# A change to a kernel

A Trainium2 kernel in raw Bass. Each change is traced through the code before it is run; then its result is given, and at the end why.

## The inputs

From the reference program:

~~~python
D_MODEL = 1024
BATCH = 1
SEQ = 512
DEPTH = 1
PLE_DIM = 256
ATTN_HEADS = 8
ATTN_KV_HEADS = 2
ATTN_HEAD_DIM = 64
ATTN_GROUPS = ATTN_HEADS // ATTN_KV_HEADS
WINDOW = 128
ATTN_BLOCK = 128
ROPE_THETA = 10000.0
DN_HEADS = 4
DN_HEAD_DIM = 128
DN_CONV = 4
DN_CHUNK = 64
D_FF = 4 * D_MODEL
EPS = 1e-6
ATTN_Q = ATTN_HEADS * ATTN_HEAD_DIM
ATTN_KV = ATTN_KV_HEADS * ATTN_HEAD_DIM
DN_W = DN_HEADS * DN_HEAD_DIM
MIX_WIDTH = ATTN_Q + DN_W
SPLIT_SIZES = (ATTN_Q, ATTN_KV, ATTN_KV, DN_W, DN_W, DN_W, DN_W, DN_HEADS, DN_HEADS)
D_IN = sum(SPLIT_SIZES)
CONV_CH = 3 * DN_W
RET_HEADS = 4
RET_DK = 128
RET_DV = 256
RET_CHUNK = 128
DIFF_HEADS = 4
DIFF_DK = 128
DIFF_DV = 256
Q_BLOCK = 128
N_GROUPS = 4
EXPERTS_PER_GROUP = 8
N_EXPERTS = 32
TOP_K = 2
D_EXPERT = 512
MOE_BLOCK = 128
RET_QK = 512
RET_V = 1024
DIFF_QK = 1024
DIFF_V = 1024
IN_OFFSETS = (512, 1024, 2048, 3072, 4096, 5120, 6144, 7168)
D_IN_2 = 8192
_drawn_inputs = setup_inputs
def setup_inputs(seed=0):
    out = dict(first_inputs(seed))
    for name, value in second_inputs(seed + 1).items():
        if name != "x":
            out[name + "_2"] = value
    return out
def setup_inputs(seed=0):
    import zlib
    import numpy as np
    out = dict(_drawn_inputs(seed))
    spreads = {}
    factors = {'sinks': 4.029,
     'norm_ple': 12.241,
     'lam_k2_2': 2.759,
     'diff_norm_2': 3.633,
     'b_router_expert_2': 3.697,
     'norm_final_2': 8.466,
     'b_router_group_2': 3.398}
    for name, (base, spread) in spreads.items():
        noise = np.random.default_rng([zlib.crc32(name.encode()), seed]).standard_normal(out[name].shape)
        drawn = base * np.exp(spread * noise) if base else spread * noise
        out[name] = __import__('jax').numpy.asarray(drawn.astype(out[name].dtype))
    for name, factor in factors.items():
        out[name] = (out[name] * factor).astype(out[name].dtype)
    return out
~~~

## The kernel

This version passes the check below. Parts that the changes do not touch are left out, as marked.

~~~python
from contextlib import ExitStack
import numpy as np
import concourse.bass as bass
from concourse import mybir
F32 = mybir.dt.float32
F32R = mybir.dt.float32r
I32 = mybir.dt.int32
ALU = mybir.AluOpType
ACT = mybir.ActivationFunctionType
AX = mybir.AxisListType.X
P = 128
D = 1024
T = 512
KT = D // P
TT = T // P
# ... lines 16 to 86 left out
def build(nc, IN, out):
    ctx = ExitStack()
    with ctx:
# ... lines 90 to 140 left out
        ps = ctx.enter_context(nc.psum_tensor("ps", [P, 8, T], F32))
# ... lines 142 to 389 left out
        def scale_tiles(dve, gain, shift=None, halfway=None, early_low=None):
            at = 8 * n_split[0]
            n_split[0] += 1
            def low(k):
                dve.wait_ge(nrm_hi, at + k + 1)
                hi = xhi[:, k, :].bitcast(F32)
                if shift is None:
                    ins = nc.vector.tensor_tensor(xlo[:, k, :], norm_x[:, k % 2, :], hi, ALU.subtract)
                else:
                    ins = nc.vector.scalar_tensor_tensor(xlo[:, k, :], norm_x[:, k % 2, :], shift[:, k:k + 1], hi,
                                                         ALU.add, ALU.subtract)
                ins.then_inc(x_ready, 1)
            for k in range(KT):
# ... lines 403 to 408 left out
                if early_low is not None and k < 3:
                    early_low(k)
                    low(k)
                elif k >= 1 and not (early_low is not None and k == 3):
                    low(k - 1)
            low(KT - 1)
# ... lines 415 to 670 left out
        def rotary_dve(dve, u, x, first):
            low, high = slice(0, P // 2), slice(P // 2, P)
            for m in range(4):
# ... lines 674 to 678 left out
                nc.vector.tensor_tensor(rot_s[low, n % 2, :], bank(u, m)[high], sin2[high], ALU.mult).then_inc(rot_mul, 1)
                nc.vector.tensor_tensor(rot_s[high, n % 2, :], bank(u, m)[low], sin2[low], ALU.mult).then_inc(lin_free[side(u)], 1)
# ... lines 681 to 697 left out
        with phase() as block:
# ... lines 699 to 1144 left out
            def _(act):
# ... lines 1146 to 1229 left out
                def high(i):
                    act.wait_ge(out_turn, i + 1)
                    nc.scalar.activation(att_slot(xhi, i), att_turned(i), ACT.Copy).then_inc(att_hi, 1)
                for i in range(1, len(AU)):
# ... lines 1234 to 1239 left out
                    high(i - 1)
                high(len(AU) - 1)
# ... lines 1242 to 1383 left out
            def _(dve):
# ... lines 1385 to 1505 left out
                def low(i):
                    dve.wait_ge(att_hi, i + 1)
                    nc.vector.tensor_tensor(att_slot(xlo, i), att_turned(i), att_slot(xhi, i).bitcast(F32),
                                            ALU.subtract).then_inc(att_lo, 1)
# ... lines 1510 to 1516 left out
                for i in range(2, len(AU)):
                    shifted(i)
                    if i >= 3:
                        low(i - 3)
# ... lines 1521 to 1524 left out
                low(len(AU) - 3)
# ... lines 1526 to 1529 left out
                low(len(AU) - 2)
# ... lines 1531 to 1535 left out
                for c in range(TT):
                    if c >= 1:
                        diffs(c)
                    if c == 0:
                        low(len(AU) - 1)
# ... lines 1541 to 1857 left out
        both = place("both", o_d + 768, [P, TT, NE])
# ... lines 1859 to 1898 left out
        xs_full, xs_done, xs_first, xs_pad = (sem(n) for n in ("xs_full", "xs_done", "xs_first", "xs_pad"))
# ... lines 1900 to 1913 left out
        xt_hi = place("xt_hi", o_arena, [P, KT, P], F32R)
        xt_lo = place("xt_lo", o_arena + D, [P, KT, P], F32R)
# ... lines 1916 to 2365 left out
                    gate_out(half, 2)
                    exponentials(7)
                    head_mean(0)
                    turned_copy(5)
                    turned_copy(6)
                    turned_copy(7)
                    gate_out(half, 3)
                    head_out(1)
                    head_mean(1)
                nc.scalar.activation(rq[:], rq[:], ACT.Ln, bias=eps_col, scale=0.5 / P).then_inc(ret_inv, 1)
                act.wait_ge(ret_inv, 1)
                nc.scalar.activation(rq[:], rq[:], ACT.Exp, scale=-0.5).then_inc(ret_inv, 1)
                for n in range(KT):
                    u, m = U_rg[n // 4], n % 4
                    act.wait_ge(lin_full, 4 * u + m + 1)
                    if n >= 2:
                        act.wait_ge(rg_mul, n - 1)
                    nc.scalar.activation(gate_s[:, n % 2, :], bank(u, m), ACT.Silu).then_inc(lin_free[side(u)], 1)
                    act.wait_ge(rg_mul, n + 1)
                    nc.scalar.activation(yhi[:, n, :], gate_f[:, n % 2, :], ACT.Copy).then_inc(rg_hi, 1)
                mix_act(act, U_gr, U_ro)
                nc.scalar.preload_act_table_set(LOG_EXP)
                b = 4 * (1 - S_DIF)
                act.wait_ge(lam_pe, 1)
                nc.scalar.activation(lam_t[:, 2:4], ps[:, b, 0:2], ACT.Exp).then_inc(lam_act, 1)
                act.wait_ge(*unit_free(U_ro[1], 3))
                for half in range(2):
                    U_f = U_dif[half][0]
                    if half:
                        dif_norm_act(act, 0)
                    tokens_out(act, U_f[2], fv)
                    attention(half)
                dif_norm_act(act, 1)
                act.wait_ge(gd_out, KT)
                for n in range(KT):
                    nc.scalar.activation(gd_sig[:, n, :], gd_sig[:, n, :], ACT.Sigmoid).then_inc(sig_made, 1)
                nc.scalar.preload_act_table_set(LOG_EXP)
                act.wait_ge(gd_full, KT)
                for n in range(KT):
                    act.wait_ge(*unit_free(U_do[n // 4], n % 4))
                    nc.scalar.activation(xhi[:, n, :], merged[:, n, :], ACT.Copy).then_inc(mrg_hi, 1)
                squares(act, 5, residual_done(U_out))
                def row_copy(n):
                    t, half = n % TT, n // TT
                    act.wait_ge(tok_full, n + 1)
                    nc.scalar.activation(x_res[:, t, half * T:half * T + T], ps[:, TOKENS[n], :], ACT.Copy).then_inc(res_done, 1)
                row_copy(0)
                act.wait_ge(nrm_sum, 5)
                nc.scalar.activation(tok_scale, sums_at, ACT.Ln, bias=eps_col).then_inc(nrm_log, 1)
                act.wait_ge(nrm_log, 6)
                nc.scalar.activation(tok_scale, tok_scale, ACT.Exp, scale=-0.5).then_inc(nrm_root, 1)
                act.wait_ge(nrm_root, 6)
                for n in range(2 * TT):
                    if n >= 1:
                        row_copy(n)
                    nc.scalar.activation(token_of(x_norm, n), by_feature(ps[:, TOKENS[n], :], 4), ACT.Identity,
                                         scale=tok_scale[:, n % TT:n % TT + 1]).then_inc(tok_hi, 1)
                    if n >= TT:
                        act.wait_ge(tok_hi, n + 1)
                        nc.scalar.dma_start(x_rows[(n - TT) * P:(n - TT) * P + P, :], x_norm[:, n - TT, :]).then_inc(x_kept, 16)
                    if n == 3:
                        act.wait_ge(rt, mark["less"])
                        nc.scalar.activation(r_a[:, :, 0:NG], r_a[:, :, 0:NG], ACT.Exp).then_inc(rt_exp, 1)
                act.wait_ge(rt, mark["gap"])
                nc.scalar.activation(r_s[:, 4, :], r_s[:, 4, :], ACT.Exp).then_inc(rt_exp, 1)
                for s in range(2):
                    act.wait_ge(m_in[s], 16)
                    nc.scalar.activation(m_hi[s][:], m_raw[s][:], ACT.Copy).then_inc(m_split, 1)
        late_ctx.close()
        hid = place("hid", o_d, [P, DE])
        ht_hi = place("ht_hi", o_d + 512, [P, DE // P, P], F32R)
        ht_lo = place("ht_lo", o_d + 1024, [P, DE // P, P], F32R)
        y_out = place("y_out", o_d + 1536, [P, D])
        fin_s = place("fin_s", o_d + 2560, [P, 3, TT])
        w_slot = place("w_slot", o_d + 2760, [P, BLOCKS])
        t_hot = place("t_hot", o_yhi, [P, K2 * TT, P])
        t_val = place("t_val", o_yhi + K2 * TT * P, [P, K2 * TT, 2, BLOCKS])
        t_col = place("t_col", o_yhi + K2 * TT * (P + 2 * BLOCKS), [P, 3, K2 * TT])
        NONE = 4 * K2 * T
        tab_dve, tab_full, tab_made = (sem(n) for n in ("tab_dve", "tab_full", "tab_made"))
        row_set, y_free, gated, h_made = (sem(n) for n in ("row_set", "y_free", "gated", "h_made"))
        h_turned, ht_h, ht_l, y_made, y_stored = (sem(n) for n in ("h_turned", "ht_h", "ht_l", "y_made", "y_stored"))
        GATE, UP, HT, TAB, YB, LB = 0, 1, 2, 3, 4, 6
        TURNS = (HT, TAB, LB, LB + 1, YB, YB + 1)
        tab_out = ps[:, TAB, 0:2 * BLOCKS].rearrange("p (v b) -> p v b", v=2)
        def blocks_count(eng):
            return eng.value_load(table[0:1, T_N:T_N + 1], min_val=0, max_val=BLOCKS - NE) + NE
        def first_token(eng, b):
            return eng.value_load(table[0:1, bass.ds(b, 1)], min_val=0, max_val=2 * T)
        def seen(b, o):
            return 6 * b + (o + 1)
        def hidden_rows(b):
            return ps[:, b, :].rearrange("p (a q k) -> p a k q", a=2, k=2)
        y_got = place("y_got", o_raw, [P, TT, K2, D])
        fin_t = place("fin_t", o_raw + K2 * TT * D, [P, TT, D])
        g_row = place("g_row", o_raw + K2 * TT * D + TT * D, [P, 2, D])
        got = [sem(f"got{t}") for t in range(TT)]
        gain_in, g_full, fin_sq, fin_rstd, out_done = (sem(n) for n in ("gain_in", "g_full", "fin_sq", "fin_rstd", "out_done"))
        fin = Steps(sem("fin"), "sum", "gate", "add")
        fin_out, fin_inv = sem("fin_out"), sem("fin_inv")
        half_full = sem("half_full")
        with phase() as block:
            @block.sync
            def _(sp):
                def load(e, c, b, o):
                    sp.wait_ge(m_used, seen(b, o - 6))
                    load_expert(sp, e, c, o % MS)
                def first_round():
                    for i in range(2):
                        load(1, UP_C + i, 1, i)
                    for i in range(2):
                        load(0, DOWN_C + i, 1, 2 + i)
                def round_of(b, e, before):
                    for i in range(2):
                        load(e, GATE_C + i, b, i - 2)
                    for i in range(2):
                        load(e, UP_C + i, b, i)
                    for i in range(2):
                        load(before, DOWN_C + i, b, 2 + i)
                def over_expert(b):
                    return sp.value_load(table[0:1, bass.ds(b + (T_E - NE), 1)], min_val=0, max_val=NE - 1)
                first_round()
                sp.wait_ge(table_made, 1)
                with sp.Fori(2, NE) as b:
                    round_of(b, b, b - 1)
                n = blocks_count(sp)
                with sp.Fori(NE, BLOCKS) as b:
                    with sp.If(b < n):
                        e = over_expert(b)
                        for i in range(2):
                            load(e, GATE_C + i, b, i - 2)
                        for i in range(2):
                            load(e, UP_C + i, b, i)
                        before = sp.value_load(table[0:1, bass.ds(b + (T_L - NE), 1)], min_val=0, max_val=NE - 1)
                        for i in range(2):
                            load(before, DOWN_C + i, b, 2 + i)
                final = sp.value_load(table[0:1, bass.ds(n + (T_L - NE), 1)], min_val=0, max_val=NE - 1)
                for i in range(2):
                    load(final, DOWN_C + i, n, i - 2)
                sp.wait_ge(m_used, seen(n, -3))
                sp.dma_start(g_row[:, 1, :], IN["norm_final_2"].unsqueeze(0).partition_broadcast(P)).then_inc(gain_in, 16)
                sp.wait_ge(y_stored, n * 16)
                for t in range(TT):
                    sp.dma_start(y_got[:, t], y_rows.rearrange("(k t p) d -> t p k d", k=K2, p=P)[t]).then_inc(got[t], 16)
                for t in range(TT):
                    sp.wait_ge(fin_out, t + 1)
                    sp.dma_start(out[0, t * P:t * P + P, :], fin_t[:, t, :]).then_inc(out_done, 16)
                sp.wait_ge(out_done, 16 * TT)
            @block.gpsimd
            def _(pool):
                def rows_stored(b):
                    nc.gpsimd.tensor_copy(row_at[:, 0:1], ridx[:, bass.ds(b, 1)]).then_inc(row_set, 1)
                    pool.wait_ge(row_set, b + 1)
                    pool.wait_ge(y_made, b + 2)
                    nc.gpsimd.tensor_tensor(p_col[:, 2:3], p_col[:, 0:1], p_col[:, 1:2], ALU.add)
                    nc.gpsimd.indirect_dma_start(y_rows, bass.IndirectOffsetOnAxis(ap=row_at[:, 0:1], axis=0), y_out[:], None,
                                                 bounds_check=K2 * T - 1, oob_is_err=False).then_inc(y_stored, 16)
                    pool.wait_ge(y_stored, b * 16 + 16)
                    nc.gpsimd.tensor_tensor(p_col[:, 3:4], p_col[:, 0:1], p_col[:, 1:2], ALU.add).then_inc(y_free, 1)
                pool.wait_ge(x_kept, 16 * TT)
                pool.wait_ge(idx_made, 1)
                for i in range(K2 * TT):
                    nc.gpsimd.indirect_dma_start(x_slot[i][:].rearrange("p k q -> p (k q)"), None, x_rows,
                                                 bass.IndirectOffsetOnAxis(ap=tok_idx[:, i:i + 1], axis=0)).then_inc(x_got[i], 16)
                pool.wait_ge(tab_made, 1)
                with pool.Fori(0, NE - 1) as b:
                    rows_stored(b)
                n = blocks_count(pool)
                with pool.Fori(NE, BLOCKS) as b:
                    with pool.If(b < n):
                        rows_stored(b - 1)
                rows_stored(n - 1)
            @block.tensor
            def _(pe):
                def product(b, o, banks, lhs_hi, lhs_lo, part):
                    pe.wait_ge(m_low, seen(b, o))
                    s, rows = o % MS, CHUNK // (T * len(banks))
                    for k in range(rows):
                        kk = part * rows + k
                        for j, bk in enumerate(banks):
                            cols = slice((k * len(banks) + j) * T, (k * len(banks) + j) * T + T)
                            last = three(ps[:, bk, :], lhs_hi[:, kk, :], lhs_lo[:, kk, :], m_hi[s][:, cols],
                                         m_lo[s][:, cols], kk == 0, kk == 2 * rows - 1)
                    last.then_inc(m_used, 1)
                def gate_up(b, o):
                    pe.wait_ge(xt_l, b + 1)
                    for i in range(2):
                        product(b, o + i, (GATE,), xt_hi, xt_lo, i)
                    for i in range(2):
                        product(b, o + 2 + i, (UP,), xt_hi, xt_lo, i)
                def turn(b):
                    pe.wait_ge(h_made, b)
                    for k in range(DE // P):
                        last = nc.tensor.transpose(ps[:, HT, k * P:k * P + P], hid[:, k * P:k * P + P], ident)
                    last.then_inc(h_turned, 1)
                def down(b, o):
                    pe.wait_ge(ht_l, b)
                    pe.wait_ge(y_made, b)
                    for i in range(2):
                        product(b, o + i, (YB, YB + 1), ht_hi, ht_lo, i)
                def round_of(b):
                    turn(b)
                    pe.wait_ge(gated, b)
                    gate_up(b, -2)
                    down(b, 2)
                def unread(n):
                    for _ in range(n):
                        nc.tensor.matmul(ps[:, LB, :], ones, cols_row[:, 0:T], start=True, stop=True)
                unread(2)
                pe.wait_ge(k_made, 7)
                for i in range(K2 * TT):
                    last = nc.tensor.matmul(ps[:, TAB, 0:K2 * TT], k_hot[:, i, :], k_val[:, i, :], start=i == 0, stop=i == K2 * TT - 1)
                last.then_inc(k_full, 1)
                def slots_turned(f, tiles, bank, used):
                    if used:
                        pe.wait_ge(xs_done, used)
                    for i in tiles:
                        pe.wait_ge(x_got[i], 16)
                        last = nc.tensor.transpose(ps[:, bank, (i - tiles[0]) * P:(i - tiles[0]) * P + P], x_slot[i][:, f, :], ident)
                    last.then_inc(xs_full, 1)
                unread(5)
                pe.wait_ge(x_got[0], 16)
                for f in range(KT):
                    last = nc.tensor.transpose(ps[:, YB + f // 4, f % 4 * P:f % 4 * P + P], x_slot[0][:, f, :], ident)
                    if f % 4 == 3:
                        last.then_inc(xs_full, 1)
                unread(2)
                pe.wait_ge(idx_made, 1)
                pe.wait_ge(xt_l, 1)
                for i in range(2):
# ... lines 2596 to 2605 stand in the diff
                pe.wait_ge(tab_dve, 9)
                pe.wait_ge(xs_done, 2 * KT)
                for i in range(K2 * TT):
                    last = nc.tensor.matmul(tab_out.rearrange("p v b -> p (v b)"), t_hot[:, i, :], t_val[:, i].rearrange("p v b -> p (v b)"),
                                            start=i == 0, stop=i == K2 * TT - 1)
                last.then_inc(tab_full, 1)
                down(1, 2)
                with pe.Fori(2, NE) as b:
                    round_of(b)
                n = blocks_count(pe)
                with pe.Fori(NE, BLOCKS) as b:
                    with pe.If(b < n):
                        round_of(b)
                turn(n)
                pe.wait_ge(ht_l, n)
                product(n, -2, (LB, LB + 1), ht_hi, ht_lo, 0)
                pe.wait_ge(m_low, seen(n, -1))
                s, rows = (MS - 1) % MS, CHUNK // (2 * T)
                for j in range(2):
                    for r in range(rows):
                        cols = slice((2 * r + j) * T, (2 * r + j) * T + T)
                        last = three(ps[:, LB + j, :], ht_hi[:, rows + r, :], ht_lo[:, rows + r, :], m_hi[s][:, cols], m_lo[s][:, cols],
                                     False, r == rows - 1)
                    last.then_inc(half_full, 1)
                for k in range(KT):
                    last = nc.tensor.transpose(ps[:, k // 4, k % 4 * P:k % 4 * P + P], mod[:, 40 + k:41 + k].to_broadcast([P, P]), ident)
                last.then_inc(g_full, 1)
            @block.scalar
            def _(act):
                def high(b, o, landed):
                    s = o % MS
                    act.wait_ge(m_in[s], landed)
                    nc.scalar.activation(m_hi[s][:], m_raw[s][:], ACT.Copy).then_inc(m_split, 1)
                def input_high(b, up):
                    start = first_token(act, b)
                    act.wait_ge(m_used, seen(b, up))
                    nc.scalar.activation(xt_hi[:], xs[:, :, bass.ds(start, P)], ACT.Copy).then_inc(xt_h, 1)
                def gate(b, o):
                    act.wait_ge(m_used, seen(b, o))
                    nc.scalar.activation(hid[:].rearrange("p (a k q) -> p a k q", a=2, k=2), hidden_rows(GATE), ACT.Silu).then_inc(gated, 1)
                def hidden_high(b):
                    act.wait_ge(h_turned, b)
                    nc.scalar.activation(ht_hi[:], ps[:, HT, :].rearrange("p (k n) -> p k n", n=P), ACT.Copy).then_inc(ht_h, 1)
                def rows_out(b, used):
                    act.wait_ge(m_used, used)
                    act.wait_ge(y_free, b + 1)
                    nc.scalar.activation(y_out[:], ps[:, YB:YB + 2, :].rearrange("p b n -> p (b n)"), ACT.Identity,
                                         scale=w_slot[:, bass.ds(b, 1)]).then_inc(y_made, 1)
                def round_of(b, up=-5):
                    if up == -5:
                        for o in (-2, -1):
                            high(b, o, 16 * b)
                    input_high(b, up)
                    for o in (0, 1):
                        high(b, o, 16 * b + 16)
                    hidden_high(b)
                    if up == -5:
                        rows_out(b - 2, seen(b - 1, 3))
                    for o in (2, 3):
                        high(b, o, 16 * b + 16)
                    gate(b, -1)
                def slots_out(f, tiles, bank, n):
                    act.wait_ge(xs_full, n + 3)
                    nc.scalar.activation(xs[:, f, tiles[0] * P:(tiles[-1] + 1) * P], ps[:, bank, 0:len(tiles) * P], ACT.Identity,
                                         bias=mod_p[:, 0, f:f + 1], scale=mod_p[:, 1, f:f + 1]).then_inc(xs_done, 1)
                nc.scalar.activation(fin_s[:, 0, 0:1], zero_col, ACT.Silu)
                for s in (2, 3):
                    high(0, s, 16)
                act.wait_ge(mp_in, 32)
                act.wait_ge(xs_full, 1)
                for f in range(4):
                    ins = nc.scalar.activation(xs[:, f, 0:P], ps[:, YB, f * P:f * P + P], ACT.Identity, bias=mod_p[:, 0, f:f + 1],
                                               scale=mod_p[:, 1, f:f + 1])
# ... lines 2679 to 2691 stand in the diff
                act.wait_ge(tab_made, 1)
                with act.Fori(2, NE) as b:
                    round_of(b)
                n = blocks_count(act)
                with act.Fori(NE, BLOCKS) as b:
                    with act.If(b < n):
                        round_of(b)
                for o in (-2, -1):
                    high(n, o, 16 * n)
                hidden_high(n)
                rows_out(n - 2, seen(n - 1, 3))
                act.wait_ge(y_free, n)
                for j in range(2):
                    act.wait_ge(half_full, j + 1)
                    ins = nc.scalar.activation(y_out[:, j * T:j * T + T], ps[:, LB + j, :], ACT.Identity, scale=w_slot[:, bass.ds(n - 1, 1)])
                ins.then_inc(y_made, 1)
                nc.scalar.activation(fin_s[:, 1, 0:1], eps_col, ACT.Sqrt)
                act.wait_ge(g_full, 1)
                nc.scalar.activation(g_row[:, 0, :], ps[:, 0:2, :].rearrange("p b n -> p (b n)"), ACT.Copy).then_inc(g_full, 1)
                def token_squares(t):
                    act.wait_ge(*fin.at("add", t))
                    nc.scalar.activation(fin_t[:, t, :], x_res[:, t, :], ACT.Square, accum_out=fin_s[:, 0, t:t + 1]).then_inc(fin_sq, 1)
                for t in range(TT):
                    token_squares(t)
                    act.wait_ge(fin_sq, t + 1)
                    nc.scalar.activation(fin_s[:, 2, t:t + 1], fin_s[:, 0, t:t + 1], ACT.Sqrt, bias=eps_col, scale=1.0 / D).then_inc(fin_rstd, 1)
            @block.vector
            def _(dve):
                def low(b, o):
                    dve.wait_ge(m_split, seen(b, o))
                    s = o % MS
                    nc.vector.tensor_tensor(m_lo[s][:], m_raw[s][:], m_hi[s][:].bitcast(F32), ALU.subtract).then_inc(m_low, 1)
                def input_low(b):
                    start = first_token(dve, b)
                    dve.wait_ge(xt_h, b + 1)
                    nc.vector.tensor_tensor(xt_lo[:], xs[:, :, bass.ds(start, P)], xt_hi[:].bitcast(F32), ALU.subtract).then_inc(xt_l, 1)
                def hidden(b, up=-5):
                    dve.wait_ge(gated, b)
                    dve.wait_ge(m_used, seen(b, up))
                    hid_rows = hid[:].rearrange("p (a k q) -> p a k q", a=2, k=2)
                    nc.vector.tensor_tensor(hid_rows, hidden_rows(UP), hid_rows, ALU.mult).then_inc(h_made, 1)
                def hidden_low(b):
                    dve.wait_ge(ht_h, b)
                    nc.vector.tensor_tensor(ht_lo[:], ps[:, HT, :].rearrange("p (k n) -> p k n", n=P), ht_hi[:].bitcast(F32),
                                            ALU.subtract).then_inc(ht_l, 1)
                def own(n, ins):
                    ins.then_inc(tab_dve, 1)
                    dve.wait_ge(tab_dve, n)
                def tables():
                    blk, rank, row = (t_col[:, i] for i in range(3))
                    at, w = dest[:].rearrange("p k t -> p (k t)"), weight[:].rearrange("p k t -> p (k t)")
                    def across(col, n):
                        return col.unsqueeze(2).to_broadcast([P, K2 * TT, n])
                    def count(n):
                        return cols_row[:, 0:n].unsqueeze(1).to_broadcast([P, K2 * TT, n])
                    own(1, nc.vector.tensor_scalar(blk, at, 1.0 / P, -(P - 1) / (2.0 * P), ALU.mult, ALU.add))
                    own(2, nc.vector.tensor_scalar(blk, blk, ROUND, None, ALU.add))
                    own(3, nc.vector.tensor_scalar(blk, blk, -ROUND, None, ALU.add))
                    own(4, nc.vector.scalar_tensor_tensor(rank, blk, -float(P), at, ALU.mult, ALU.add))
                    own(5, nc.vector.tensor_scalar(row, cols_row[:, 0:2 * T:P], p_col[:, 1:2], -float(NONE), ALU.add, ALU.add))
                    own(6, nc.vector.tensor_tensor(t_val[:, :, 0, :], count(BLOCKS), across(blk, BLOCKS), ALU.is_equal))
                    own(7, nc.vector.tensor_tensor(t_val[:, :, 1, :], t_val[:, :, 0, :], across(w, BLOCKS), ALU.mult))
                    own(8, nc.vector.tensor_tensor(t_val[:, :, 0, :], t_val[:, :, 0, :], across(row, BLOCKS), ALU.mult))
                    nc.vector.tensor_tensor(t_hot[:], count(P), across(rank, P), ALU.is_equal).then_inc(tab_dve, 1)
                def tables_out():
                    dve.wait_ge(tab_full, 1)
                    own(10, nc.vector.tensor_scalar(ridx_f[:, 0:BLOCKS], tab_out[:, 0], float(NONE), None, ALU.add))
                    nc.vector.tensor_copy(ridx[:, 0:BLOCKS], ridx_f[:, 0:BLOCKS])
                    nc.vector.tensor_copy(w_slot[:], tab_out[:, 1]).then_inc(tab_made, 1)
                def round_of(b, up=-5):
                    hidden(b, up)
                    if up == -5:
                        low(b, -2)
                    input_low(b)
                    if up == -5:
                        low(b, -1)
                    low(b, 0)
                    if up != -5:
                        tables()
                    low(b, 1)
                    hidden_low(b)
                    low(b, 2)
                    if up != -5:
                        tables_out()
                    low(b, 3)
                v = nc.vector
                def step(ins):
                    ins.then_inc(rt, 1)
                    n_rt[0] += 1
                    dve.wait_ge(rt, n_rt[0])
                def chosen(of, out):
                    step(v.tensor_tensor(r_prod[:], hot[:], of.unsqueeze(1).to_broadcast([P, K2, TT, NE]), ALU.mult))
                    step(v.tensor_reduce(out.rearrange("p k t -> p (k t)"), r_prod[:].rearrange("p k t e -> p (k t) e"), AX, ALU.add))
                def slot_tokens():
                    def made(n, ins):
                        ins.then_inc(k_made, 1)
                        dve.wait_ge(k_made, n)
                    tile, rank = k_col[:, 0], k_col[:, 1]
                    at, token = pos[:].rearrange("p k t -> p (k t)"), k_id[:].rearrange("p k t -> p (k t)")
                    def across(col, n):
                        return col.unsqueeze(2).to_broadcast([P, K2 * TT, n])
                    def count(n):
                        return cols_row[:, 0:n].unsqueeze(1).to_broadcast([P, K2 * TT, n])
                    made(1, v.tensor_scalar(tile, at, 1.0 / P, -(P - 1) / (2.0 * P), ALU.mult, ALU.add))
                    made(2, v.tensor_scalar(tile, tile, ROUND, None, ALU.add))
                    made(3, v.tensor_scalar(tile, tile, -ROUND, None, ALU.add))
                    made(4, v.scalar_tensor_tensor(rank, tile, -float(P), at, ALU.mult, ALU.add))
                    made(5, v.tensor_tensor(k_val[:], count(K2 * TT), across(tile, K2 * TT), ALU.is_equal))
                    made(6, v.tensor_tensor(k_val[:], k_val[:], across(token, K2 * TT), ALU.mult))
                    v.tensor_tensor(k_hot[:], count(P), across(rank, P), ALU.is_equal).then_inc(k_made, 1)
                def block_tables():
                    step(v.tensor_scalar(n_e[:, 3, :], counts, 1.0 / P, None, ALU.mult))
                    step(v.tensor_tensor(n_cmp[:], n_e[:, 3, :].unsqueeze(2).to_broadcast([P, NE, TT - 1]),
                                         idx8[:, 1:TT].unsqueeze(1).to_broadcast([P, NE, TT - 1]), ALU.is_gt))
                    step(v.tensor_reduce(n_e[:, 0, :], n_cmp[:], AX, ALU.add))
                    step(v.tensor_tensor_scan(n_e[:, 1, :], r_one[:], n_e[:, 0, :], 0.0, ALU.mult, ALU.add))
                    step(v.tensor_tensor(n_e[:, 2, :], n_e[:, 1, :], n_e[:, 0, :], ALU.subtract))
                    step(v.tensor_tensor(n_tab[:, 0], n_e[0:1, 1, :].unsqueeze(1).to_broadcast([1, NOV, NE]),
                                         idx8[0:1, :].unsqueeze(2).to_broadcast([1, NOV, NE]), ALU.is_le))
                    step(v.tensor_reduce(n_cnt[:, 0], n_tab[:, 0], AX, ALU.add))
                    step(v.tensor_scalar(n_cnt[:, 0], n_cnt[:, 0], float(NE - 1), None, ALU.min))
                    step(v.tensor_tensor(n_tab[:, 0], n_cnt[:, 0].unsqueeze(2).to_broadcast([1, NOV, NE]),
                                         idx_e[0:1, :].unsqueeze(1).to_broadcast([1, NOV, NE]), ALU.is_equal))
                    step(v.scalar_tensor_tensor(n_e[:, 6, :], n_e[:, 2, :], -float(P), n_e[:, 5, :], ALU.mult, ALU.add))
                    step(v.tensor_tensor(n_tab[:, 1], n_tab[:, 0], n_e[0:1, 6, :].unsqueeze(1).to_broadcast([1, NOV, NE]), ALU.mult))
                    step(v.tensor_reduce(n_cnt[:, 1], n_tab[:, 1], AX, ALU.add))
                    step(v.tensor_scalar(n_cnt[:, 2], idx8[0:1, :], float(P), float(P), ALU.mult, ALU.add))
                    step(v.tensor_tensor(n_cnt[:, 3], n_cnt[:, 1], n_cnt[:, 2], ALU.add))
                    v.tensor_copy(table[:, 0:NE], n_e[0:1, 5, :])
                    v.tensor_copy(table[:, NE:NE + NOV], n_cnt[:, 3])
                    v.tensor_copy(table[:, T_L:T_L + 1], idx_e[0:1, NE - 1:NE])
                    v.tensor_copy(table[:, T_E:T_E + NOV], n_cnt[:, 0])
                    v.tensor_copy(table[:, T_N:T_N + 1], n_e[0:1, 1, NE - 1:NE]).then_inc(table_made, 1)
                    step(v.scalar_tensor_tensor(slot[:], idx_e.unsqueeze(1).to_broadcast([P, TT, NE]), float(P), ranks, ALU.mult, ALU.add))
                    step(v.scalar_tensor_tensor(n_e[:, 7, :], n_e[:, 2, :], float(NE - 1), idx_e, ALU.add, ALU.subtract))
                    step(v.tensor_scalar(n_e[:, 7, :], n_e[:, 7, :], float(P), None, ALU.mult))
                    step(v.scalar_tensor_tensor(over[:], ranks, float(P), n_e[:, 7, :].unsqueeze(1).to_broadcast([P, TT, NE]),
                                                ALU.is_ge, ALU.mult))
                    mark["ranks"] = n_rt[0]
                    step(v.tensor_tensor(slot[:], slot[:], over[:], ALU.add))
                    chosen(slot[:], dest[:])
                nc.vector.memset(w_slot[:, 0:1], 0.0).then_inc(y_made, 1)
                nc.vector.memset(w_slot[:, 1:2], 0.0).then_inc(y_free, 1)
                slot_tokens()
                dve.wait_ge(rt_exp, 1)
                step(v.tensor_reduce(r_s[:, 0, :], r_a[:, :, 0:NG], AX, ALU.add))
                dve.wait_ge(rt_exp, 2)
                step(v.tensor_scalar(r_s[:, 5, :], r_s[:, 4, :], 1.0, None, ALU.add))
                step(v.tensor_tensor(r_s[:, 5, :], r_s[:, 5, :], r_s[:, 0, :], ALU.mult))
                step(v.reciprocal(weight[:, 0, :], r_s[:, 5, :]))
                v.tensor_tensor(weight[:, 1, :], weight[:, 0, :], r_s[:, 4, :], ALU.mult)
                dve.wait_ge(k_full, 1)
                v.tensor_copy(tok_idx[:], ps[:, TAB, 0:K2 * TT]).then_inc(idx_made, 1)
                for o in (0, 1, 2):
                    low(0, o)
                dve.wait_ge(mp_in, 32)
                dve.wait_ge(xs_full, 2)
                for f in range(4, KT):
                    ins = v.tensor_scalar(xs[:, f, 0:P], ps[:, YB + 1, (f - 4) * P:(f - 4) * P + P], mod_p[:, 1, f:f + 1], mod_p[:, 0, f:f + 1],
                                          ALU.mult, ALU.add)
                ins.then_inc(xs_first, 1)
                dve.wait_ge(xs_first, 2)
# ... lines 2854 to 2862 stand in the diff
                    round_of(b)
                n = blocks_count(dve)
                with dve.Fori(NE, BLOCKS) as b:
                    with dve.If(b < n):
                        round_of(b)
                low(n, -2)
                hidden(n)
                low(n, -1)
                hidden_low(n)
                for t in range(TT):
                    a, b = y_got[:, t, 0, :], y_got[:, t, 1, :]
                    dve.wait_ge(got[t], 16)
                    nc.vector.tensor_tensor(a, a, b, ALU.add).then_inc(fin.sem, 1)
                    dve.wait_ge(*fin.at("sum", t))
                    if t == 0:
                        dve.wait_ge(g_full, 2)
                    nc.vector.tensor_tensor(a, a, g_row[:, 0, :], ALU.mult).then_inc(fin.sem, 1)
                    dve.wait_ge(*fin.at("gate", t))
                    nc.vector.tensor_tensor(x_res[:, t, :], x_res[:, t, :], a, ALU.add).then_inc(fin.sem, 1)
                dve.wait_ge(gain_in, 16)
                for t in range(TT):
                    dve.wait_ge(fin_rstd, t + 1)
                    nc.vector.reciprocal(fin_s[:, 0, t:t + 1], fin_s[:, 2, t:t + 1]).then_inc(fin_inv, 1)
                    dve.wait_ge(fin_inv, t + 1)
                    nc.vector.scalar_tensor_tensor(fin_t[:, t, :], x_res[:, t, :], fin_s[:, 0, t:t + 1], g_row[:, 1, :],
                                                   ALU.mult, ALU.mult).then_inc(fin_out, 1)
CONSTANTS = {"k_base": const_base, "k_attn": const_attn, "k_delta": const_delta, "k_mix2": const_mix2, "k_moe": const_moe}
def kernel(**inputs):
    import concourse.bacc as bacc
    from concourse.bass_utils import run_bass_kernel_spmd
    nc = bacc.Bacc("TRN2", target_bir_lowering=False, num_devices=1)
    arrays, args = {}, {}
    for name, a in [*inputs.items(), *((name, make()) for name, make in CONSTANTS.items())]:
        a = np.ascontiguousarray(a)
        arrays[f"in_{name}_dram"] = a
        args[name] = nc.dram_tensor(f"in_{name}_dram", a.shape, mybir.dt.from_np(a.dtype), kind="ExternalInput").ap()
    out = nc.dram_tensor("out_dram", (1, T, D), F32, kind="ExternalOutput").ap()
    build(nc, args, out)
    r = run_bass_kernel_spmd(nc, [arrays], core_ids=[0])
    return r.results[0]["out_dram"]
~~~

## The check

Each version is built for the chip and then run in the instruction-level simulator with its race detector on. The run must end, and the outputs must be finite and agree with the reference within bounds. A version can fail by a data race, a semaphore race, a deadlock, NaN or inf, wrong values, a read of memory that it has not written, or a refusal by the build. The simulator fills memory that was never written with NaN and refuses most reads of bytes that still belong to an earlier tile.

## Change 1, to the kernel above

~~~diff
--- before.py
+++ after.py
@@ -2596,10 +2596,10 @@
                     product(0, i, (GATE,), xt_hi, xt_lo, i)
                 for f in range(KT):
                     slots_turned(f, range(1, TT), TURNS[f % 6], max(0, f - 5))
-                product(0, 2, (UP,), xt_hi, xt_lo, 0)
+                for i in range(2):
+                    product(0, 2 + i, (UP,), xt_hi, xt_lo, i)
                 for f in range(KT):
                     slots_turned(f, range(TT, 2 * TT), TURNS[(KT + f) % 6], KT + f - 5)
-                product(0, 3, (UP,), xt_hi, xt_lo, 1)
                 turn(1)
                 pe.wait_ge(gated, 1)
                 gate_up(1, -2)
@@ -2679,13 +2679,13 @@
                 ins.then_inc(xs_first, 1)
                 act.wait_ge(xs_first, 2)
                 nc.scalar.activation(xt_hi[:], xs[:, :, 0:P], ACT.Copy).then_inc(xt_h, 1)
-                high(1, -2, 16)
+                for o in (-2, -1):
+                    high(1, o, 16)
                 for f in range(KT):
                     slots_out(f, range(1, TT), TURNS[f % 6], f)
-                high(1, -1, 16)
+                gate(0, 1)
                 for f in range(KT):
                     slots_out(f, range(TT, 2 * TT), TURNS[(KT + f) % 6], KT + f)
-                gate(0, 1)
                 act.wait_ge(table_made, 1)
                 act.wait_ge(xs_done, 2 * KT)
                 round_of(1, -3)
@@ -2854,9 +2854,9 @@
                 dve.wait_ge(xt_h, 1)
                 v.tensor_tensor(xt_lo[:], xs[:, :, 0:P], xt_hi[:].bitcast(F32), ALU.subtract).then_inc(xt_l, 1)
                 low(0, 3)
-                low(1, -2)
+                for o in (-2, -1):
+                    low(1, o)
                 block_tables()
-                low(1, -1)
                 dve.wait_ge(table_made, 1)
                 round_of(1, -3)
                 with dve.Fori(2, NE) as b:
~~~

### Trace

1. Hunks in order.
 - PE: `product(0, 3, (UP,), ...)` moves from behind the second `slots_turned` loop to directly behind `product(0, 2, ...)`. It touches bank 1, slot 3 and `m_low`/`m_used`.
 - ACT: `high(1, -1, 16)` moves ahead of the first `slots_out` loop (`m_hi[5]`, `m_split`). `gate(0, 1)` moves ahead of the second (bank 0, `hid`, `gated`).
 - DVE: `low(1, -1)` moves ahead of `block_tables()` (`m_lo[5]`, `m_low`).

2. Which slot is o = -1? `load` waits for the chunk six places earlier, and each slot gains 16 per block: `high(b, o, 16 * b)` for o = -2, -1 and `16 * b + 16` for 0..3. This fits MS = 6, so o = -2 is slot 4 and o = -1 is slot 5. The printed `first_round` loads only slots 0..3, so slot 5's first load is issued in left-out code. No printed increment of `m_in[5]` depends on the moved ACT instructions.

3. `m_split` count. The previous phase makes 1 and 2, `for s in (2, 3)` makes 3 and 4, then (1,-2) makes 5 and (1,-1) makes 6. `low(1, -1)` waits `seen(1, -1)` = 6+(-1)+1 = 6. The next `high(1, 0)` makes 7 = `seen(1, 0)`. The chunk order is unchanged.

4. `m_low` count. `low(0, 0..2)` gives 1..3, `low(0, 3)` gives 4, and the moved pair gives 5 and 6. `product(0, 3)` waits for 4. Could PE now wait on something behind itself? `low(0, 3)` stands behind waits on `xs_full` 2, `xs_first` 2 and `xt_h` 1. All come from the x_slot[0] transposes, which PE issued before `product(0, 0)`; `m_split` 4 comes from ACT's opening instructions. No cycle.

5. `m_used`. GATE gives 1, 2; UP gives 3, 4; block 1 GATE gives 5, 6. Only the moment of 4 moves. Who uses it?
 - SP's load into slot 3 waits `seen(1, -3)` = 4. Slot 3's raw data has then been read by `high` and `low`, since the product waited on `m_low` 4.
 - `input_high(1, -3)` waits for 4 before rewriting `xt_hi`, whose last reader is `product(0, 3)`. It also stands behind `act.wait_ge(xs_done, 2 * KT)`.
 - DVE's `hidden(1, -3)` waits for `gated` 1 and 4, so both UP halves are complete before bank 1 is read.

6. Could the earlier 4 let `tables()` write `t_hot` at `o_yhi` before the x_slot transposes finish, should those share bytes? `input_low(1)` precedes `tables()` and waits `xt_h` 2. ACT makes that only after `xs_done` 16, which follows every `slots_out`, hence every transpose. Closed by `act.wait_ge(xs_done, 2 * KT)`.

7. PSUM during transposes. TURNS uses banks 2, 3, 6, 7, 4, 5; none is 0 or 1. At second-loop f=0, bank 6 waits for `xs_done` 3, which covers first-loop f=2. At f=4, TURNS[0] = 2 waits for 7, covering first-loop f=6. At f=7, bank 7 waits for 10, covering n=9. Moving the UP product does not alter these. UP accumulates in bank 1: part 0 opens with kk=0, part 1 closes with kk=7, with nothing else in the bank.

8. `gate(0, 1)` waits `seen(0, 1)` = 2, both GATE halves. It reads bank 0 while PE may write bank 1 or TURNS banks. The Trainium skill's PSUM page makes collisions a matter of bank and quadrant; these are different banks. PE next writes bank 0 in `gate_up(1, -2)`, behind `pe.wait_ge(gated, 1)`. DVE reads `hid` behind `gated` 1.

9. Does the early `hid` write hit live bytes? Formerly it followed all x_slot transposes; now it can precede those of tiles 4..7. `hid` occupies o_d..o_d+512. The placement of `x_slot` is in left-out lines, so the overlap cannot be decided. Against `block_tables()`, the old gate was already unordered with the DVE arithmetic, so no old order there is lost. The k_hot reads precede the first slot transposes on PE and are complete by then.

10. The same question for `m_hi[5]` and `m_lo[5]`. The old `high(1, -1)` followed the transposes of tiles 1..3, and the old `low(1, -1)` followed `block_tables()`. Their placements are also left out. The printed names show no shared bytes, but an alias with x_slot or with router scratch would become a race or wrong data. Residual risk, not a finding.

11. ACT and PE progress. ACT consumes first-loop results, waits for `m_used` 2 (already issued before those transposes), then consumes the second loop. PE's second loop at f=0 needs `xs_done` 3, made before the gate. The last trip waits `xs_full` 18 = 2 + 16. No cycle through `gate`.

12. `block_tables()` keeps its internal `step` count, since `low` does not touch `rt`. `table_made` comes later, but ACT awaits it after its transposes' work and DVE needs only `m_split` 6, issued before any `slots_out`.

13. All counts close, and bank use and accumulation stay ordered. The riskiest visible access is the early `hid` write: `dve.wait_ge(gated, b)` and `pe.wait_ge(h_made, b)` close its consumers, while aliasing with unprinted placements stays open. The forecast is a pass, with a data race through such an alias as the main alternative.

Verdict before the run: it passes the check (chance of passing: 77 in 100).

### Result

The version failed with a data race.

~~~text
PsumBankConflict: PSUM bank conflict (core 0): Activation READ(ps) and the earlier PE WRITE(ps) both use PSUM bank 2, partitions 0-31, and nothing orders them: the earlier instruction is PE instruction #5661 and engine Activation is only synchronized with PE instructions through #5645.
Prior Instruction I-11467 :  PE Matmult out=[dt.float32@ps_set+1408:[[4096, 128], [1, 128]]] in=[dt.float32@cbase_57_set:[[512, 128], [1, 128]], dt.float32@hid_10911_set+384:[[512, 128], [1, 128]]] start_tensor_calc=True stop_tensor_calc=True is_transpose=True tile_size=(128, 128) tile_position=(0, 0)  update:S[h_turned]++1
Current Instruction I-11883 : ACT Activation wait:S[xs_full]>=15 out=[dt.float32@xs_7490_set+5120:[[9216, 128], [1, 512]]] in=[dt.float32@ps_set+1024:[[4096, 128], [1, 512]], dt.float32@mod_p_7445_set+4:[[16, 128], [1, 1]], dt.float32@mod_p_7445_set+12:[[16, 128], [1, 1]], 0] func=ActivationFunctionType.Identity  update:S[xs_done]++1
~~~

## Trying a fix

The ACT read waits `xs_full` 15 = n + 3, so n = 12 = `KT + 4`: second-loop f = 4 on `TURNS[0]` = `HT`, bank 2. PE #5645 is that trip's last transpose; three trips of four transposes and four in `turn(1)` lead to #5661, which writes bank 2 from `hid`. PE's last `slots_turned` waits only for `xs_done` 10. Formerly `gate(0, 1)` followed every `slots_out`, so `gated` 1, then `hidden(1, -3)` and `h_made` 1, ordered `turn(1)` after this read. Moving `gate(0, 1)` before the second loop removed that order. PE must see n = 12's increment, `xs_done` 13, before `turn(1)`. A wait there keeps the early gate; the later uses of banks 0, 1, 3, 4 and 5 stay behind `xt_l` 2 or `xs_done` 16.

~~~diff
--- before.py
+++ after.py
@@ -2601,4 +2601,5 @@
                 for f in range(KT):
                     slots_turned(f, range(TT, 2 * TT), TURNS[(KT + f) % 6], KT + f - 5)
+                pe.wait_ge(xs_done, KT + 5)
                 turn(1)
                 pe.wait_ge(gated, 1)
~~~

`xs_done` 13 comes from the third and last `slots_out` on bank 2, so the transposes of `turn(1)` can no longer meet that read. ACT makes it from `xs_full` 15, which PE issued earlier, and its gate needs only `m_used` 2, also earlier, so no cycle arises. Increments 14 to 16 follow 13 in ACT order. No count or space changes. What remains is a fault hidden behind this one, such as an alias in left-out placements. Chance of passing: 91 in 100.

The patched version passed the check.

The run confirms that ordering `turn(1)` behind the last slot read of `HT` is enough for the check; the patched version was not run on a chip. The patch cures the fault and keeps every moved line of the change. It gives up any overlap of `turn(1)` with the trips of `slots_out` up to that read. Placing `gate(0, 1)` after second-loop trip f=4 would carry the same order through `gated` and `h_made`.

## Why change 1 failed

TensorE may write a PSUM bank and quadrant only when that write is ordered after the earlier reads of the same bank and quadrant by another engine. Before the change, program order on ACT supplied that, and `gated` carried it on.

The Trainium skill's PSUM page says a TensorE write overlapping a ScalarE read in one bank and quadrant raises `PSUM_COLLISION` and can spoil the read. A chip is exposed too whenever timing lets them meet.

The trace in hindsight. Step 7 stopped short. It checked reuse only inside the slot loops, as if nothing else wrote those banks next. It even named bank 2 at f=4, yet never set it beside `ps[:, HT, ...]` in `turn`, printed with `HT` = 2.

Step 8 followed `gated` only to bank 0 and `hid`. It did not ask what the old place of `gate(0, 1)` had guaranteed to `turn(1)` through `hidden(1, -3)`. Setting PE's last `xs_done` wait before `turn(1)` against the count of the last bank 2 read would have shown the gap. Step 13's claim that "bank use and accumulation stay ordered" is therefore false.

Step 2's last sentence is too wide. In round 2, SP's load into slot 5 waits for `m_used` 6, which PE makes only behind `gated` 1 and, through `m_low` 6, behind `high(1, -1)`. Only the first load, which `high(1, -1, 16)` awaits, matters for a cycle there; it is issued in left-out code. This had no part in the failure.

The aliasing doubts in steps 9 and 10 were not the reported fault. The patched version keeps those early `gate(0, 1)`, `high(1, -1)` and `low(1, -1)` placements and passed the simulator; the layout itself stays unprinted.

To carry over. When an increment moves ahead of PSUM reads on its engine, follow its waiters through other engines to the next write of each bank those reads use, and compare the highest read count known there with the one needed. Include writers outside the rotating bank list. Do the same where the increment moves ahead of PSUM writes, and for later reads by another engine as well as writes.
